# A change to a kernel

A Trainium2 kernel in raw Bass. Each change is traced through the code before it is run; then its result is given, and at the end why.

## The inputs

From the reference program:

~~~python
D_MODEL = 1024
BATCH = 1
SEQ = 1024
DEPTH = 2
GRID_W = 64
CTX_LEN = 256
Q_BLOCK = 128
ROPE_BASE = 10000.0
RMS_EPS = 1e-6
LN_EPS = 1e-5
MLA_HEADS = 8
MLA_Q_LORA = 384
MLA_KV_LORA = 256
MLA_NOPE = 64
MLA_ROPE = 32
MLA_V = 64
MLA_QK = MLA_NOPE + MLA_ROPE
MLA_SCALE = MLA_QK ** -0.5
HEAD_DIM = 64
GQA_HEADS = 8
GQA_KV_HEADS = 2
GQA_GROUP = GQA_HEADS // GQA_KV_HEADS
GQA_SCALE = HEAD_DIM ** -0.5
MIX_WIDTH = MLA_HEADS * MLA_V + GQA_HEADS * HEAD_DIM
IN_SPLITS = (MLA_Q_LORA,
             MLA_Q_LORA + MLA_KV_LORA,
             MLA_Q_LORA + MLA_KV_LORA + MLA_ROPE,
             MLA_Q_LORA + MLA_KV_LORA + MLA_ROPE + GQA_HEADS * HEAD_DIM,
             MLA_Q_LORA + MLA_KV_LORA + MLA_ROPE + (GQA_HEADS + GQA_KV_HEADS) * HEAD_DIM)
IN_COLS = MLA_Q_LORA + MLA_KV_LORA + MLA_ROPE + (GQA_HEADS + 2 * GQA_KV_HEADS) * HEAD_DIM
N_GROUPS = 4
EXPERTS_PER_GROUP = 8
N_EXPERTS = N_GROUPS * EXPERTS_PER_GROUP
TOP_K = 2
D_FF_EXPERT = 512
MOE_BLOCK = 128
def setup_inputs(seed: int = 0) -> dict:
    key = jax.random.key(seed)
    ks = jax.random.split(key, 26)
    f32 = jnp.float32
    L, D = DEPTH, D_MODEL
    def nrm(k, shape, scale):
        return jax.random.normal(k, shape, f32) * scale
    return {
        "x": nrm(ks[0], (BATCH, SEQ, D), 1.0),
        "c": nrm(ks[1], (BATCH, D), 1.0),
        "ctx": nrm(ks[2], (BATCH, CTX_LEN, D), 1.0),
        "c_ctx": nrm(ks[3], (D,), 1.0),
        "w_ada": nrm(ks[4], (L, D, 6 * D), D ** -0.5),
        "b_ada": nrm(ks[5], (L, 6 * D), 0.02),
        "w_in": nrm(ks[6], (L, D, IN_COLS), D ** -0.5),
        "g_q_a": 1.0 + nrm(ks[7], (L, MLA_Q_LORA), 0.02),
        "w_q_b": nrm(ks[8], (L, MLA_Q_LORA, MLA_HEADS * MLA_QK), MLA_Q_LORA ** -0.5),
        "g_kv_a": 1.0 + nrm(ks[9], (L, MLA_KV_LORA), 0.02),
        "w_kv_b": nrm(ks[10], (L, MLA_KV_LORA, MLA_HEADS * (MLA_NOPE + MLA_V)), MLA_KV_LORA ** -0.5),
        "g_gqa_q": 1.0 + nrm(ks[11], (L, HEAD_DIM), 0.02),
        "g_gqa_k": 1.0 + nrm(ks[12], (L, HEAD_DIM), 0.02),
        "w_o": nrm(ks[13], (L, MIX_WIDTH, D), MIX_WIDTH ** -0.5 * BETA),
        "ln1_g": 1.0 + nrm(ks[14], (L, D), 0.02),
        "ln1_b": nrm(ks[15], (L, D), 0.02),
        "w_router_grp": nrm(ks[16], (L, D, N_GROUPS), D ** -0.5),
        "b_router_grp": nrm(ks[17], (L, N_GROUPS), 0.01),
        "w_router_exp": nrm(ks[18], (L, D, N_EXPERTS), D ** -0.5),
        "b_router_exp": nrm(ks[19], (L, N_EXPERTS), 0.01),
        "w_gate": nrm(ks[20], (L, N_EXPERTS, D, D_FF_EXPERT), D ** -0.5),
        "w_up": nrm(ks[21], (L, N_EXPERTS, D, D_FF_EXPERT), D ** -0.5),
        "w_down": nrm(ks[22], (L, N_EXPERTS, D_FF_EXPERT, D), D_FF_EXPERT ** -0.5 * BETA),
        "ln2_g": 1.0 + nrm(ks[23], (L, D), 0.02),
        "ln2_b": nrm(ks[24], (L, D), 0.02),
    }
def setup_inputs(seed=0):
    import zlib
    import numpy as np
    out = dict(_drawn_inputs(seed))
    spreads = {}
    factors = {'ctx': 4.284,
     'g_q_a': 8.0,
     'g_kv_a': 8.0,
     'g_gqa_q': 8.0,
     'g_gqa_k': 8.0,
     'b_router_grp': 8.0,
     'b_router_exp': 6.266}
    for name, (base, spread) in spreads.items():
        noise = np.random.default_rng([zlib.crc32(name.encode()), seed]).standard_normal(out[name].shape)
        drawn = base * np.exp(spread * noise) if base else spread * noise
        out[name] = __import__('jax').numpy.asarray(drawn.astype(out[name].dtype))
    for name, factor in factors.items():
        out[name] = (out[name] * factor).astype(out[name].dtype)
    return out
~~~

## The kernel

This version passes the check below. Parts that the changes do not touch are left out, as marked.

~~~python
import numpy as np
import concourse.bass as bass
from concourse import mybir
from contextlib import ExitStack, contextmanager
F32 = mybir.dt.float32
I32 = mybir.dt.int32
F32R = mybir.dt.float32r
ALU = mybir.AluOpType
ACT = mybir.ActivationFunctionType
AX = mybir.AxisListType
P = 128
D = 1024
# ... lines 13 to 15 left out
KC = D // P
# ... lines 17 to 31 left out
G_ALL = H_GQA + H_KV
Z_V = Z_G + G_ALL * HD
Z_ALL = Z_V + H_KV * HD
NGRP, PER, NE, TOPK, FF = 4, 8, 32, 2, 512
# ... lines 36 to 39 left out
AD_N, AD_Q, AD_K, AD_BUF = 1024, 256, 2, 4
# ... lines 41 to 46 left out
        self.eng, self.sem, self.base, self.n = eng, sem, 0, 0
# ... lines 48 to 66 left out
def projections(nc, A, S, C, R, layer):
# ... lines 68 to 70 left out
    with ExitStack() as cx:
        new_semaphore = cx.enter_context(semaphores(nc))
        def sb(name, shape, dt=F32):
            return cx.enter_context(nc.sbuf_tensor(f"{name}{layer}", shape, dt))
        def sem(name, start=1):
            return new_semaphore(f"{name}{layer}", start)
# ... lines 77 to 84 left out
        hT = sb("hT", [P, KC, P])
# ... lines 86 to 89 left out
        rstd = sb("rstd", [P, 2 + G_ALL])
# ... lines 91 to 108 left out
        tp = [cx.enter_context(nc.psum_tensor(f"tp{b}_{layer}", [P, 4, P], F32)) for b in range(2)]
# ... lines 110 to 121 left out
        else:
# ... lines 123 to 134 left out
            gate_loaded, late_gate = sem("gate_loaded", 0), sem("late_gate", 0)
            y_first, y_used, c_step, mv_ready = sem("y_first"), sem("y_used"), sem("c_step"), sem("mv_ready")
            c_rstd, c_centered, x_ready, x_stored = sem("c_rstd"), sem("c_centered"), sem("x_ready"), sem("x_stored")
            c_veps, c_used = sem("c_veps"), sem("c_used")
        w_loaded, x_loaded, z_loaded = sem("w_loaded"), sem("x_loaded"), [sem(f"z_loaded{n}", 0) for n in range(3)]
        prep = sem("prep", 0)
        t_full, freed, hi_done = sem("t_full"), [sem("freed0"), sem("freed1")], sem("hi_done")
# ... lines 142 to 147 left out
        block = cx.enter_context(nc.Block())
# ... lines 149 to 157 left out
        def _(sp):
# ... lines 159 to 221 left out
        def _(pool):
            def gather(t):
                pool.dma_start(cy[:, :, :], S["y_s"].rearrange("(t p k) n -> t p k n", p=P, k=TOPK)[t]).then_inc(y_loaded, 16)
            def spread(t):
                pool.wait_ge(mv_ready, t + 2)
                nc.gpsimd.tensor_tensor(cveps[:, :], cmv[:, 1:2], C["eps"][:, 15:16], ALU.add).then_inc(c_veps, 1)
                pool.wait_ge(c_veps, t + 2)
                nc.gpsimd.tensor_tensor(crstd[:, :], cveps[:, :], C["mhalf"][:, 0:1], ALU.pow).then_inc(c_rstd, 1)
            if not first_layer:
                gather(0)
            if first_layer:
# ... lines 233 to 237 left out
                bias = A["b_ada"].rearrange("l n -> (l n)").rearrange("(i j n) -> j i n", j=4, n=AD_Q)
# ... lines 239 to 253 left out
            def norm(t):
                pool.wait_ge(norm_in, t + 2)
                pool.wait_ge(act_step, 2 * t + 3)
                nc.gpsimd.tensor_tensor(ms[:, :], ms[:, :], C["eps"][:, 0:2 + G_ALL], ALU.add).then_inc(eps_added, 1)
                pool.wait_ge(eps_added, t + 2)
                nc.gpsimd.tensor_tensor(rstd[:, :], ms[:, :], C["mhalf"][:, 0:2 + G_ALL], ALU.pow).then_inc(norm_out, 1)
# ... lines 260 to 286 left out
        def _(act):
            def part_a1(t, g):
                act.wait_ge(t_full, g + 2)
                act.wait_ge(z_full, 3 * t + 1)
                for k in range(4):
                    ins = nc.scalar.activation(hT[:, k, :], tp[0][:, k, :], ACT.Identity,
                                               bias=modt[:, bass.ds(t, 1), 0, k:k + 1].rearrange("p a b -> p (a b)"),
                                               scale=modt[:, bass.ds(t, 1), 1, k:k + 1].rearrange("p a b -> p (a b)"))
# ... lines 295 to 307 left out
            def first_y(t):
                act.wait_ge(y_loaded, 16 * (t + 1))
                act.wait_ge(y_used, t + 1)
                nc.scalar.activation(cv[:, :], cy[:, 0, :], ACT.Copy,
                                     scale=R["wt"][:, 0, bass.ds(t, 1)]).then_inc(y_first, 1)
# ... lines 313 to 320 left out
            def part_a2(t):
# ... lines 322 to 329 left out
                nc.scalar.activation(qa[:, 0:3, :].rearrange("p a n -> p (a n)"), z[:, 0:QLORA], ACT.Copy,
                                     scale=rstd[:, 0:1])
                nc.scalar.activation(qa[:, 3:5, :].rearrange("p a n -> p (a n)"), z[:, QLORA:Z_KR], ACT.Copy,
                                     scale=rstd[:, 1:2]).then_inc(qa_ready, 1)
# ... lines 334 to 429 left out
        def _(dve):
# ... lines 431 to 537 left out
            def ad_take(step):
# ... lines 539 to 541 left out
                row = ad_row[:, bass.ds(step, 1), :].rearrange("p a n -> p (a n)")
# ... lines 543 to 612 left out
        def _(pe):
# ... lines 614 to 721 left out
def attention(nc, S, C, layer):
    G0 = H_MLA // 2
    first_layer = layer < DEPTH - 1
    U = []
# ... lines 726 to 728 left out
        for half in range(2):
            U.append((pair, CT + half * LT // 2, LT // 2, NT))
    LATENT = [u for u in range(len(U)) if U[u][3] == NT]
# ... lines 732 to 734 left out
    def place(u):
# ... lines 736 to 753 left out
    begun = [(v, s) for v in early for s in range(2 * U[v][2])] + [(LATENT[1], s) for s in range(2)]
# ... lines 755 to 778 left out
    with ExitStack() as cx:
        new_semaphore = cx.enter_context(semaphores(nc))
        def sb(n, shape, dt=F32):
            return cx.enter_context(nc.sbuf_tensor(f"at_{n}{layer}", shape, dt))
        def sem(n):
            return new_semaphore(f"at_{n}{layer}", 0)
# ... lines 785 to 802 left out
        k_loaded, g_loaded, v_loaded = [[sem(f"k_loaded{s}{x}") for x in range(2)] for s in range(2)], [sem(f"g_loaded{x}") for x in range(2)], sem("v_loaded")
# ... lines 804 to 808 left out
        r_full, den_taken, inv_done, ot_ready, o_stored = sem("r_full"), sem("den_taken"), sem("inv_done"), sem("ot_ready"), [sem(f"o_stored{s}") for s in range(2)]
        block = cx.enter_context(nc.Block())
# ... lines 811 to 830 left out
        def _(sp):
# ... lines 832 to 877 left out
        def _(pe):
# ... lines 879 to 981 left out
        def _(act):
# ... lines 983 to 1012 left out
            nc.scalar.activation(kl[HD:HD + 1, :, :].rearrange("p h n -> p (h n)"),
                                 ones[HD:HD + 1, :].to_broadcast([1, H_KV * NT * P]), ACT.Copy).then_inc(ones_set, 1)
# ... lines 1015 to 1027 left out
        def _(dve):
# ... lines 1029 to 1032 left out
            def accumulate(u, k):
# ... lines 1034 to 1037 left out
                if k == 1:
                    if u >= 2:
                        dve.wait_ge(r_full, u - 1)
# ... lines 1041 to 1061 left out
            dve.wait_ge(r_full, u + 1)
# ... lines 1063 to 1071 left out
        def _(pool):
            pool.wait_ge(k_loaded[0][1], 16)
            pool.wait_ge(q_loaded[2][1], 16)
            pool.dma_start(va[:, :, :], S["v_s"].rearrange("(t p) n -> p t n", p=P)).then_inc(v_loaded, 16)
            pool.dma_start(kg[:, :, :].bitcast(F32), S["k_gqa"][:, 0:H_KV, :]).then_inc(g_loaded[0], 16)
            pool.dma_start(kl[0:HD, :, :].bitcast(F32), S["k_gqa"][0:HD, H_KV:2 * H_KV, :]).then_inc(g_loaded[1], 16)
            for u in range(len(U) - 1):
                nq, s = U[u][2] * P, u % 2
                n = 2 * nq // RC
                pool.wait_ge(den_taken, u + 1)
                for h in range(2):
                    pool.dma_start(S["den_s"][s:s + 1, h * nq:(h + 1) * nq], den[VD * h:VD * h + 1, s, 0:nq]).then_inc(den_kept, 16)
                pool.wait_ge(den_kept, 32 * (u + 1))
                pool.dma_start(dc[0:n, s, :], S["den_s"][s, 0:2 * nq].rearrange("(p b) -> p b", b=RC)).then_inc(dc_loaded, 16)
                pool.wait_ge(inv_done, u + 1)
                pool.dma_start(S["inv_s"][s, 0:2 * nq].rearrange("(p b) -> p b", b=RC), rc[0:n, s, :]).then_inc(r_kept, 16)
                pool.wait_ge(r_kept, 16 * (u + 1))
                if u >= 2:
                    pool.wait_ge(ot_ready, u - 1)
                for h in range(2):
                    pool.dma_start(rinv[VD * h:VD * h + VD, s, 0:nq], S["inv_s"][s, h * nq:(h + 1) * nq].partition_broadcast(VD)).then_inc(r_spread, 16)
                pool.wait_ge(r_spread, 32 * (u + 1))
                if u >= 2:
                    pool.wait_ge(o_stored[s], 16 * (u // 2))
                nc.gpsimd.tensor_tensor(ot[:, s, 0:U[u][2], :].rearrange("p a n -> p (a n)"), raw[:, s, 0:nq],
                                        rinv[:, s, 0:nq], ALU.mult).then_inc(ot_ready, 1)
def norm_steps(nc, dve, ch, u, stats, mv, rs_wait, gain, bias, out, filler):
# ... lines 1099 to 1102 left out
    rstd = rs_wait(nc.vector.bn_aggr(mv[:, :], stats[:, :, :]))
    ch.link(nc.vector.tensor_scalar(u[:, :], u[:, :], mv[:, 0:1], rstd, ALU.subtract, ALU.mult))
    ch.link(nc.vector.tensor_tensor(u[:, :], u[:, :], gain, ALU.mult))
    return nc.vector.tensor_tensor(out, u[:, :], bias, ALU.add)
def pool_rstd(nc, pool, C, mv, veps, rstd, mv_ready, eps_done, rstd_ready, t):
    pool.wait_ge(mv_ready, t + 2)
# ... lines 1109 to 1115 stand in the diff
    streams = (0, 1) if n_ctx else (1,)
    NR = NGRP + NE
    WP = 4
    PK = KC // WP
    name = f"{layer}"
    with ExitStack() as cx:
        new_semaphore = cx.enter_context(semaphores(nc))
        def sb(n, shape, dt=F32):
            return cx.enter_context(nc.sbuf_tensor(f"mr_{n}_{name}", shape, dt))
        def sem(n):
            return new_semaphore(f"mr_{n}_{name}", 0)
# ... lines 1127 to 1131 left out
        bc = sb("bc", [P, 2, 3, D])
        ln = sb("ln", [P, 2, D])
# ... lines 1134 to 1139 left out
        x1 = sb("x1", [P, D])
        hs = sb("hs", [P, D])
        h = sb("h", [P, D])
        hT = sb("hT", [P, KC, P])
        stats = sb("stats", [P, 2, 6])
# ... lines 1145 to 1163 stand in the diff
            return ap.rearrange("(t p) n -> t p n", p=P)[t + first]
        @block.sync
        def _(sp):
            def load(t):
                sp.dma_start(ot[:, t % 2], S["o_s"][t + first]).then_inc(o_loaded[t % 2], 16)
            load(0)
            for p in range(WP):
# ... lines 1171 to 1176 stand in the diff
        @block.gpsimd
        def _(pool):
            def rows(part, n, done):
                c0 = layer * 6 * D + part * D
                for stream in streams:
                    pool.dma_start(bc[:, stream, n, :], S["ada"][stream, c0:c0 + D].partition_broadcast(P)).then_inc(done, 16)
            rows(2, 0, gate_loaded)
            pool.dma_start(ln[:, 0, :], A["ln1_g"][layer].partition_broadcast(P)).then_inc(v_loaded, 16)
            pool.dma_start(ln[:, 1, :], A["ln1_b"][layer].partition_broadcast(P)).then_inc(v_loaded, 16)
            rows(4, 2, v_loaded)
            rows(3, 1, v_loaded)
            pool.dma_start(w_r[:, :, 0:NGRP], A["w_router_grp"][layer].rearrange("(p a) n -> p a n", a=KC)).then_inc(v_loaded, 16)
            pool.dma_start(w_r[:, :, NGRP:NR], A["w_router_exp"][layer].rearrange("(p a) n -> p a n", a=KC)).then_inc(v_loaded, 16)
            pool.dma_start(b_r[:, 0:NGRP], A["b_router_grp"][layer].partition_broadcast(P)).then_inc(v_loaded, 16)
            pool.dma_start(b_r[:, NGRP:NR], A["b_router_exp"][layer].partition_broadcast(P)).then_inc(v_loaded, 16)
            for t in range(n_tiles):
                pool.wait_ge(mv_ready, t + 1)
# ... lines 1194 to 1201 stand in the diff
                act.wait_ge(o_loaded[t % 2], 16 * (t // 2 + 1))
                if t >= 2:
                    act.wait_ge(mix_full, 2 * (t - 1))
# ... lines 1205 to 1211 stand in the diff
                else:
                    src = row(S["x_s"], t)
                act.dma_start(xt[:, :], src).then_inc(x_loaded, 16)
            load_x(0)
            take_o(0)
            for p in range(WP):
                part = slice(p * PK, (p + 1) * PK)
                act.wait_ge(w_loaded[p], 16)
                nc.scalar.activation(wh[:, part, :], w_o[:, part, :], ACT.Copy).then_inc(wh_done, 1)
            take_o(1)
            for t in range(n_tiles):
                if t > 0:
# ... lines 1224 to 1238 stand in the diff
        @block.tensor
        def _(pe):
            def product(t, n, k):
                out, cols = mps[t % 2][:, n * 512:(n + 1) * 512], slice(n * 512, (n + 1) * 512)
# ... lines 1243 to 1245 left out
            def half(t, n):
                for k in range(KC):
                    ins = product(t, n, k)
                ins.then_inc(mix_full, 1)
            def turn(t):
# ... lines 1251 to 1263 stand in the diff
                    ins = nc.tensor.matmul(rp[:, 0:NR], hT[:, k, :], w_r[:, k, :], start=(k == 0), stop=(k == KC - 1))
                ins.then_inc(r_full, 1)
# ... lines 1266 to 1273 left out
            for t in range(1, n_tiles):
# ... lines 1275 to 1279 left out
                half(t, 0)
                if t == 2:
                    pe.wait_ge(v_loaded, 16 * V_LOADS)
                if t >= 2:
                    route(t - 2)
                half(t, 1)
            for t in range(n_tiles - 2, n_tiles):
                turn(t)
                route(t)
        @block.vector
        def _(dve):
# ... lines 1291 to 1299 stand in the diff
            def norm(t):
                stream = 0 if t < n_ctx else 1
                for n in range(2):
                    dve.wait_ge(mix_full, 2 * t + n + 1)
                    nc.vector.tensor_tensor(u[:, n * 512:(n + 1) * 512], mps[t % 2][:, n * 512:(n + 1) * 512],
                                            bc[:, stream, 0, n * 512:(n + 1) * 512], ALU.mult).then_inc(gated, 1)
                dve.wait_ge(gated, 2 * t + 2)
                dve.wait_ge(x_loaded, 16 * (t + 1))
# ... lines 1308 to 1311 left out
                dve.wait_ge(stats_done, 2 * t + 2)
                nc.vector.memset(filler[:, :], 0.0)
# ... lines 1314 to 1353 stand in the diff
    MAXB = nt
    with ExitStack() as cx:
        new_semaphore = cx.enter_context(semaphores(nc))
        def sb(n, shape, dt=F32):
# ... lines 1358 to 1364 stand in the diff
        m2 = sb("m2", [P, nt])
        q = sb("q", [P, nt])
# ... lines 1367 to 1376 left out
        before = sb("before", [P, nt + 1, NE])
# ... lines 1378 to 1392 left out
        nobody = sb("nobody", [P, nj])
        ids = cx.enter_context(nc.psum_tensor(f"rt_ids{layer}", [P, 512], F32))
# ... lines 1395 to 1407 stand in the diff
            nc.scalar.activation(ex[:, :, :], ex[:, :, :], ACT.Exp).then_inc(exps, 1)
            act.wait_ge(shifted, 3)
            nc.scalar.activation(e2[:, :], e2[:, :], ACT.Exp).then_inc(exps, 1)
        @block.tensor
        def _(pe):
            pe.wait_ge(cnt_ready, 2)
            nc.tensor.matmul(pp[:, 0:(nt + 1) * NE], C["ones"][:, :], before[:, :, :].rearrange("p t e -> p (t e)"), start=True, stop=False)
            nc.tensor.matmul(pp[:, 0:nt * NE], C["tri"][:, :], cnt[:, :, :].rearrange("p t e -> p (t e)"), start=False, stop=True).then_inc(prefix_done, 1)
            pe.wait_ge(slots_ready, 2)
            for k in range(TOPK):
                for t in range(nt):
                    ins = nc.tensor.matmul(ids[:, 0:nj], at_slot[:, k, t, :], in_step[:, k, t, :],
                                           start=(k == 0 and t == 0), stop=(k == TOPK - 1 and t == nt - 1))
            ins.then_inc(ids_done, 1)
        @block.vector
        def _(dve):
# ... lines 1424 to 1427 left out
            def first_equal(out, x, mx, rev, n):
                rr = r[:, :, 0:n]
                ch.link(V.tensor_tensor(rr, x, wide(mx, n), ALU.is_equal))
                ch.link(V.tensor_tensor(rr, rr, rev.unsqueeze(1).to_broadcast([P, nt, n]), ALU.mult))
                ch.link(V.tensor_reduce(q[:, :], rr, AX.X, ALU.max))
# ... lines 1433 to 1439 stand in the diff
            ch.link(V.tensor_tensor(sel[:, :, :, :], le, ohg[:, :, :].unsqueeze(3).to_broadcast([P, nt, NGRP, PER]), ALU.mult))
            ch.link(V.tensor_reduce(leg[:, :, :], sel[:, :, :, :].rearrange("p t g x -> p t x g"), AX.X, ALU.add))
            ch.link(V.tensor_reduce(m1[:, :], leg[:, :, :], AX.X, ALU.max))
            first_equal(oh[0][:, :, :], leg[:, :, :], m1[:, :], T["rev"][:, :], PER)
            ch.link(V.scalar_tensor_tensor(leg[:, :, :], oh[0][:, :, :], -BIG, leg[:, :, :], ALU.mult, ALU.add))
            ch.link(V.tensor_reduce(m2[:, :], leg[:, :, :], AX.X, ALU.max))
            V.tensor_tensor(e2[:, :], m2[:, :], m1[:, :], ALU.subtract).then_inc(shifted, 1)
            first_equal(oh[1][:, :, :], leg[:, :, :], m2[:, :], T["rev"][:, :], PER)
# ... lines 1448 to 1462 left out
            ch.link(V.tensor_tensor(R["wt"][:, 0, 0:nt], m[:, :], pstar[:, :], ALU.mult))
            ch.link(V.tensor_tensor(R["wt"][:, 1, 0:nt], R["wt"][:, 0, 0:nt], e2[:, :], ALU.mult))
# ... lines 1465 to 1471 left out
            ch.link(V.tensor_tensor(b3, nbk[:, :].unsqueeze(1).to_broadcast([P, NE, NE]), T["upto"][:, :, :], ALU.mult))
# ... lines 1473 to 1485 left out
            ch.link(V.tensor_tensor(again[:, :], T["step_no"][:, 0:nj], filled.to_broadcast([P, nj]), ALU.is_lt))
            b2 = again[:, :].rearrange("p (j s) -> p s j", s=2)[:, 0, :]
            ch.link(V.tensor_reduce(steps_half[:, :], b2, AX.X, ALU.add))
            ch.link(V.scalar_tensor_tensor(first[:, :], T["odd"][:, 0:nj], steps_half[:, 0:1], T["half"][:, 0:nj], ALU.mult, ALU.add))
            ch.link(V.tensor_tensor(again[:, :], T["step_no"][:, 0:nj], filled.to_broadcast([P, nj]), ALU.is_ge))
# ... lines 1491 to 1495 left out
            V.tensor_tensor(in_step[:, :, :, :], in_step[:, :, :, :],
                            T["row"][:, :, t0:NT].unsqueeze(3).to_broadcast([P, TOPK, nt, nj]), ALU.mult).then_inc(slots_ready, 1)
# ... lines 1498 to 1510 left out
            dve.wait_ge(ids_done, 2)
# ... lines 1512 to 1514 left out
def experts(nc, A, S, C, R, layer):
# ... lines 1516 to 1521 left out
    with ExitStack() as cx:
        new_semaphore = cx.enter_context(semaphores(nc))
        def sb(n, shape, dt=F32):
            return cx.enter_context(nc.sbuf_tensor(f"ex_{n}{layer}", shape, dt))
        def sem(n, start=1):
            return new_semaphore(f"ex_{n}{layer}", start)
# ... lines 1528 to 1539 left out
        tx = [cx.enter_context(nc.psum_tensor(f"ex_tx{b}_{layer}", [P, 4, P], F32)) for b in range(2)]
# ... lines 1541 to 1545 left out
        x_loaded = [sem(f"x_loaded{u}", 0) for u in range(2)]
# ... lines 1547 to 1552 left out
        block = cx.enter_context(nc.Block(no_gpsimd_drain=True))
# ... lines 1554 to 1556 left out
        def _(pool):
# ... lines 1558 to 1585 left out
        def _(sp):
            n = filled(sp)
            for b in range(nb):
                u = b % 2
                with sp.If(b < n):
                    for p in range(PIECES):
                        sp.wait_ge(raw_full[u][p], 16 * (b // 2 + 2))
                    sp.wait_ge(x_loaded[u], 16 * (b // 2 + 2))
                    sp.wait_ge(y_stored[u], 16 * (b // 2 + 1))
                    sp.sem_inc(y_left, 1)
        @block.tensor
        def _(pe):
# ... lines 1598 to 1659 left out
        def _(act):
            def take_x(b, k):
                act.wait_ge(x_turned, 2 * b + k + 2)
                nc.scalar.activation(xh[:, 4 * k:4 * k + 4, :], tx[k][:, :, :], ACT.Copy).then_inc(xh_done, 1)
            def high(u, p, loads, used):
# ... lines 1665 to 1668 left out
                nc.scalar.activation(wh[:, q], wr[:, u, p], ACT.Copy).then_inc(hi_done, 1)
            def take_h(b, k):
                act.wait_ge(h_turned, 2 * b + k + 2)
                nc.scalar.activation(hh[:, 2 * k:2 * k + 2, :], th[k][:, 0:2, :], ACT.Copy).then_inc(hh_done, 1)
            def out(b, u, m):
                act.wait_ge(y_full, 2 * b + m + 2)
                nc.scalar.activation(y[:, u, m * 512:(m + 1) * 512], yp[:, m * 512:(m + 1) * 512], ACT.Copy).then_inc(y_out, 1)
# ... lines 1676 to 1704 left out
        def _(dve):
            def rest_x(b, k):
                dve.wait_ge(xh_done, 2 * b + k + 2)
                nc.vector.tensor_tensor(xl[:, 4 * k:4 * k + 4, :], tx[k][:, :, :], xh[:, 4 * k:4 * k + 4, :].bitcast(F32),
                                        ALU.subtract).then_inc(xl_done, 1)
            def rest_h(b, k):
                dve.wait_ge(hh_done, 2 * b + k + 2)
                nc.vector.tensor_tensor(hl[:, 2 * k:2 * k + 2, :], th[k][:, 0:2, :], hh[:, 2 * k:2 * k + 2, :].bitcast(F32),
                                        ALU.subtract).then_inc(hl_done, 1)
            def low(b, u, p):
                q = (2 * u + p) % 4
                dve.wait_ge(hi_done, PIECES * b + p + 2)
                nc.vector.tensor_tensor(wl[:, q], wr[:, u, p], wh[:, q].bitcast(F32), ALU.subtract).then_inc(lo_done, 1)
# ... lines 1718 to 1741 left out
def combine(nc, A, S, C, R, layer, out):
    t0 = CT
    nt = NT - t0
    with ExitStack() as cx:
        new_semaphore = cx.enter_context(semaphores(nc))
        def sb(n, shape):
            return cx.enter_context(nc.sbuf_tensor(f"cb_{n}{layer}", shape, F32))
        def sem(n):
            return new_semaphore(f"cb_{n}{layer}", 0)
        y = sb("y", [P, nt, TOPK, D])
        x = sb("x", [P, nt, D])
        bc = sb("bc", [P, 3, D])
# ... lines 1754 to 1756 left out
        x2 = sb("x2", [P, 2, D])
        stats = sb("stats", [P, 2, 2, 6])
# ... lines 1759 to 1771 stand in the diff
            def spread(t):
                pool.wait_ge(mv_ready, t + 1)
# ... lines 1774 to 1792 stand in the diff
            for t in range(nt):
                sp.dma_start(y[:, t], ys[t + t0]).then_inc(y_loaded[t], 16)
            for t in range(nt):
                sp.wait_ge(x2_ready, t + 1)
                sp.dma_start(out[0].rearrange("(t p) n -> t p n", p=P)[t], x2[:, t % 2, :]).then_inc(out_stored[t % 2], 16)
            for b in range(2):
                sp.wait_ge(out_stored[b], 16 * (nt // 2))
        @block.scalar
        def _(act):
            def first_row(t):
                act.wait_ge(y_loaded[t], 16)
# ... lines 1804 to 1815 stand in the diff
            act.dma_start(bc[:, 0, :], S["ada"][1, c0:c0 + D].partition_broadcast(P)).then_inc(gate_loaded, 16)
            act.dma_start(bc[:, 1, :], A["ln2_g"][layer].partition_broadcast(P)).then_inc(norm_loaded, 16)
# ... lines 1818 to 1836 stand in the diff
                dve.wait_ge(gated, t + 1)
                dve.wait_ge(x_loaded[t], 16)
                nc.vector.scalar_tensor_tensor(w, x[:, t, :], ALPHA, w, ALU.mult, ALU.add).then_inc(added, 1)
                dve.wait_ge(added, t + 1)
                for n in range(2):
                    nc.vector.bn_stats(stats[:, t % 2, n, :], u[:, t % 2, n * 512:(n + 1) * 512]).then_inc(stats_done, 1)
# ... lines 1843 to 1856 stand in the diff
    def dram(name, shape):
        S[name] = nc.dram_tensor(name, shape, F32, kind="Internal").ap()
    dram("x_s", [NT * P, D])
    dram("h_s", [NT * P, D])
    dram("o_s", [NT, P, KC, P])
    dram("ada", [2, DEPTH * 6 * D])
    dram("q_mla", [NT, 2, QK, H_MLA, P])
    dram("q_gqa", [NT, P, H_GQA, P])
    dram("k_mla", [2, QK, H_MLA, NT * P])
    dram("k_gqa", [P, 2 * H_KV, NT * P])
    dram("v_s", [NT * P, (H_MLA + H_KV) * VD])
    dram("y_s", [NT * P * TOPK, D])
    dram("den_s", [2, 2 * 512])
    dram("inv_s", [2, 2 * 512])
    with ExitStack() as cx:
        C = {k: cx.enter_context(nc.sbuf_tensor(f"c_{k}", list(consts[k].shape), F32)) for k in CONSTS}
        C["dram"] = consts
        R = {"lg": cx.enter_context(nc.sbuf_tensor("logits", [P, NT, NGRP + NE], F32)),
             "wt": cx.enter_context(nc.sbuf_tensor("weights", [P, TOPK, NT], F32)),
             "src": cx.enter_context(nc.sbuf_tensor("row_from", [P, NJ], I32)),
             "dst": cx.enter_context(nc.sbuf_tensor("row_to", [P, NJ], I32)),
# ... lines 1878 to 1883 stand in the diff
                for k in CONSTS:
                    n = len(consts[k].shape)
                    at = (slice(None),) * n
                    sp.dma_start(C[k][at], consts[k]).then_inc(loaded, 16)
                sp.wait_ge(loaded, 16 * len(CONSTS))
        for layer in range(DEPTH):
            projections(nc, A, S, C, R, layer)
            if stop == "proj":
                return S
# ... lines 1893 to 1902 stand in the diff
        combine(nc, A, S, C, R, DEPTH - 1, out)
    return S
# ... lines 1905 to 1907 left out
def constants():
# ... lines 1909 to 1914 left out
    def all_rows(v):
        return np.ascontiguousarray(np.broadcast_to(np.asarray(v, f), (P,) + np.shape(v)))
    c["rev"] = all_rows(np.arange(PER, 0, -1))
    c["edges"] = all_rows(P * np.arange(NT))
    step = np.arange(NJ)
    c["step_no"] = all_rows(P * step)
    c["odd"] = all_rows(P * (step % 2))
    c["half"] = all_rows(P * (step // 2))
    c["place"] = (2 * i[:, None] + np.arange(2)).astype(f)
    c["slot"] = all_rows(i)
    tok = P * np.arange(NT) + i[:, None]
    c["row"] = (TOPK * tok[:, None, :] + np.arange(TOPK)[:, None] + 1).astype(f)
    e = np.arange(NE)
    c["upto"] = all_rows(e[:, None] >= e[None, :])
    pos = np.arange(SEQ)
    rc = np.stack([pos // GRID_W, pos % GRID_W]).astype(f)
    for name, dim in (("rope_mla", ROPE), ("rope_gqa", HD)):
        half = dim // 2
# ... lines 1933 to 1943 left out
def kernel(**inputs):
# ... lines 1945 to 1947 left out
    arrays, A, consts = {}, {}, {}
    for name in _INS:
        a = np.ascontiguousarray(inputs[name])
        arrays[f"in_{name}"] = a
        A[name] = nc.dram_tensor(f"in_{name}", a.shape, mybir.dt.from_np(a.dtype), kind="ExternalInput").ap()
    for name, a in constants().items():
        arrays[f"const_{name}"] = a
        consts[name] = nc.dram_tensor(f"const_{name}", a.shape, F32, kind="ExternalInput").ap()
# ... lines 1956 to 1959 left out
~~~

## The check

Each version is built for the chip and then run in the instruction-level simulator with its race detector on. The run must end, and the outputs must be finite and agree with the reference within bounds. A version can fail by a data race, a semaphore race, a deadlock, NaN or inf, wrong values, a read of memory that it has not written, or a refusal by the build. The simulator fills memory that was never written with NaN and refuses most reads of bytes that still belong to an earlier tile. The race detector takes semaphore waits and drains, with what follows from them, as order. Queue order serves between TensorE's matmuls and transposes, except in the row-tile case below; on another engine it does not order a compute instruction's write after an earlier compute instruction's read, whatever the distance. It also counts as data races, when nothing orders them, two engines on one PSUM bank and 32-partition quadrant, reads included; two matmuls from different row tiles of one tiling mode into one bank and quadrant; and two Pool instructions in which different Q7 cores both read or both write the same 16 partitions, the cores being counted from each operand's start partition. A wait on an engine's compute instruction covers its earlier compute instructions. Most reads of SBUF or PSUM bytes last written under another tensor's name are refused, padding included.

## Change 1, to the kernel above

~~~diff
--- before.py
+++ after.py
@@ -1109,7 +1109,7 @@
     nc.gpsimd.tensor_tensor(veps[:, :], mv[:, 1:2], C["eps"][:, 15:16], ALU.add).then_inc(eps_done, 1)
     pool.wait_ge(eps_done, t + 2)
     nc.gpsimd.tensor_tensor(rstd[:, :], veps[:, :], C["mhalf"][:, 0:1], ALU.pow).then_inc(rstd_ready, 1)
-def mix_and_route(nc, A, S, C, LG, layer):
+def mix_and_route(nc, A, S, C, T, LG, layer):
     first = 0 if layer < DEPTH - 1 else CT
     n_tiles = NT - first
     n_ctx = CT - first
@@ -1145,19 +1145,18 @@
         mv = sb("mv", [P, 2])
         veps = sb("veps", [P, 1])
         rstd = sb("rstd", [P, 1])
-        shift = sb("shift", [P, 1])
         filler = sb("filler", [P, 1])
         tp = [cx.enter_context(nc.psum_tensor(f"mr_tp{b}_{name}", [P, 4, P], F32)) for b in range(2)]
         mps = [cx.enter_context(nc.psum_tensor(f"mr_mp{b}_{name}", [P, D], F32)) for b in range(2)]
         rp = cx.enter_context(nc.psum_tensor(f"mr_rp_{name}", [P, 512], F32))
         w_loaded, o_loaded = [sem(f"w_loaded{p}") for p in range(WP)], [sem(f"o_loaded{b}") for b in range(2)]
         wh_done, wl_done, oh_done, ol_done = sem("wh_done"), sem("wl_done"), sem("oh_done"), sem("ol_done")
-        gate_loaded, v_loaded, x_loaded, scaled = sem("gate_loaded"), sem("v_loaded"), sem("x_loaded"), sem("scaled")
+        gate_loaded, v_loaded, x_loaded = sem("gate_loaded"), sem("v_loaded"), sem("x_loaded")
         mix_full, gated, added, stats_done = sem("mix_full"), sem("gated"), sem("added"), sem("stats_done")
-        mv_ready, eps_done, rstd_done, shift_ready = sem("mv_ready"), sem("eps_done"), sem("rstd_done"), sem("shift_ready")
-        normed, gained, x1_ready, h_scaled, h_ready = sem("normed"), sem("gained"), sem("x1_ready"), sem("h_scaled"), sem("h_ready")
+        mv_ready, eps_done, rstd_done, centered = sem("mv_ready"), sem("eps_done"), sem("rstd_done"), sem("centered")
+        folded, x1_ready, h_ready = sem("folded"), sem("x1_ready"), sem("h_ready")
         x1_stored, h_stored = sem("x1_stored"), sem("h_stored")
-        t_full, t_act, t_dve, r_full, r_taken = sem("t_full"), sem("t_act"), sem("t_dve"), sem("r_full"), sem("r_taken")
+        t_full, t_taken, r_full, r_taken = sem("t_full"), sem("t_taken"), sem("r_full"), sem("r_taken")
         V_LOADS = 2 * len(streams) + 6
         block = cx.enter_context(nc.Block())
         def row(ap, t):
@@ -1171,6 +1170,8 @@
                 part = slice(p * PK, (p + 1) * PK)
                 sp.dma_start(w_o[:, part, :], A["w_o"][layer].rearrange("(a p) n -> p a n", p=P)[:, part, :]).then_inc(w_loaded[p], 16)
             load(1)
+            for k, tile in T["tiles"].items():
+                sp.dma_start(tile[(slice(None),) * len(tile.shape)], C["dram"][k]).then_inc(T["loaded"], 16)
             for t in range(2, n_tiles):
                 sp.wait_ge(ol_done, t - 1)
                 load(t)
@@ -1194,8 +1195,6 @@
                 nc.gpsimd.tensor_tensor(veps[:, :], mv[:, 1:2], C["eps"][:, 15:16], ALU.add).then_inc(eps_done, 1)
                 pool.wait_ge(eps_done, t + 1)
                 nc.gpsimd.tensor_tensor(rstd[:, :], veps[:, :], C["mhalf"][:, 0:1], ALU.pow).then_inc(rstd_done, 1)
-                pool.wait_ge(rstd_done, t + 1)
-                nc.gpsimd.tensor_scalar(shift[:, :], mv[:, 0:1], rstd[:, 0:1], -1.0, ALU.mult, ALU.mult).then_inc(shift_ready, 1)
         @block.scalar
         def _(act):
             def take_o(t):
@@ -1205,7 +1204,11 @@
                 nc.scalar.activation(oh[:, t % 2], ot[:, t % 2], ACT.Copy).then_inc(oh_done, 1)
             def take_h(t):
                 act.wait_ge(t_full, 2 * t + 1)
-                nc.scalar.activation(hT[:, 0:4, :], tp[0][:, :, :], ACT.Copy).then_inc(t_act, 1)
+                if t > 0:
+                    act.wait_ge(r_full, t)
+                nc.scalar.activation(hT[:, 0:4, :], tp[0][:, :, :], ACT.Copy).then_inc(t_taken, 1)
+                act.wait_ge(t_full, 2 * t + 2)
+                nc.scalar.activation(hT[:, 4:8, :], tp[1][:, :, :], ACT.Copy).then_inc(t_taken, 1)
             def load_x(t):
                 if layer == 0:
                     src = A["ctx"][0].rearrange("(t p) n -> t p n", p=P)[t] if t < n_ctx else A["x"][0].rearrange("(t p) n -> t p n", p=P)[t - n_ctx]
@@ -1224,15 +1227,13 @@
                     take_h(t - 1)
                 if t + 2 < n_tiles:
                     take_o(t + 2)
-                act.wait_ge(shift_ready, t + 1)
-                nc.scalar.activation(z[:, :], u[:, :], ACT.Identity, bias=shift[:, 0:1], scale=rstd[:, 0:1]).then_inc(normed, 1)
                 if t + 1 < n_tiles:
                     act.wait_ge(added, t + 1)
                     load_x(t + 1)
+                act.wait_ge(h_ready, t + 1)
+                act.dma_start(row(S["h_s"], t), h[:, :]).then_inc(h_stored, 16)
                 act.wait_ge(x1_ready, t + 1)
                 act.dma_start(row(S["x_s"], t), x1[:, :]).then_inc(x1_stored, 16)
-                act.wait_ge(h_ready, t + 1)
-                act.dma_start(row(S["h_s"], t), h[:, :]).then_inc(h_stored, 16)
             take_h(n_tiles - 1)
             act.wait_ge(x1_stored, 16 * n_tiles)
             act.wait_ge(h_stored, 16 * n_tiles)
@@ -1251,13 +1252,12 @@
                 pe.wait_ge(h_ready, t + 1)
                 for b in range(2):
                     if t > 0:
-                        pe.wait_ge(t_act if b == 0 else t_dve, t)
+                        pe.wait_ge(t_taken, 2 * t - 1 + b)
                     for k in range(4):
                         ins = nc.tensor.transpose(tp[b][:, k, :], h[:, bass.ts(4 * b + k, P)], C["ident"][:, :])
                     ins.then_inc(t_full, 1)
             def route(t):
-                pe.wait_ge(t_act, t + 1)
-                pe.wait_ge(t_dve, t + 1)
+                pe.wait_ge(t_taken, 2 * t + 2)
                 if t > 0:
                     pe.wait_ge(r_taken, t)
                 for k in range(KC):
@@ -1291,9 +1291,6 @@
             def rest_o(t):
                 dve.wait_ge(oh_done, t + 1)
                 nc.vector.tensor_tensor(ol[:, t % 2], ot[:, t % 2], oh[:, t % 2].bitcast(F32), ALU.subtract).then_inc(ol_done, 1)
-            def take_h(t):
-                dve.wait_ge(t_full, 2 * t + 2)
-                nc.vector.tensor_copy(hT[:, 4:8, :], tp[1][:, :, :]).then_inc(t_dve, 1)
             def logits(t):
                 dve.wait_ge(r_full, t + 1)
                 nc.vector.tensor_tensor(LG[:, t + first, :], rp[:, 0:NR], b_r[:, :], ALU.add).then_inc(r_taken, 1)
@@ -1314,40 +1311,42 @@
                 nc.vector.bn_aggr(mv[:, :], stats[:, :, :]).then_inc(mv_ready, 1)
                 if t + 2 < n_tiles:
                     rest_o(t + 2)
-                dve.wait_ge(normed, t + 1)
-                if t == 0:
-                    dve.wait_ge(v_loaded, 16 * V_LOADS)
-                    for s in streams:
-                        nc.vector.tensor_scalar(bc[:, s, 2, :], bc[:, s, 2, :], 1.0, None, ALU.add).then_inc(scaled, 1)
-                    dve.wait_ge(scaled, len(streams))
-                else:
-                    dve.wait_ge(x1_stored, 16 * t)
-                nc.vector.tensor_tensor(z[:, :], z[:, :], ln[:, 0, :], ALU.mult).then_inc(gained, 1)
-                dve.wait_ge(gained, t + 1)
-                nc.vector.tensor_tensor(x1[:, :], z[:, :], ln[:, 1, :], ALU.add).then_inc(x1_ready, 1)
-                dve.wait_ge(x1_ready, t + 1)
-                nc.vector.tensor_tensor(hs[:, :], x1[:, :], bc[:, stream, 2, :], ALU.mult).then_inc(h_scaled, 1)
-                dve.wait_ge(h_scaled, t + 1)
+                dve.wait_ge(mv_ready, t + 1)
+                nc.vector.scalar_tensor_tensor(hs[:, :], u[:, :], mv[:, 0:1], bc[:, stream, 2, :], ALU.subtract, ALU.mult).then_inc(centered, 1)
+                nc.vector.scalar_tensor_tensor(z[:, :], u[:, :], mv[:, 0:1], ln[:, 0, :], ALU.subtract, ALU.mult).then_inc(centered, 1)
+                dve.wait_ge(centered, 2 * t + 2)
+                dve.wait_ge(rstd_done, t + 1)
                 if t > 0:
                     dve.wait_ge(h_stored, 16 * t)
-                nc.vector.tensor_tensor(h[:, :].rearrange("p (a q) -> p q a", a=KC), hs[:, :].rearrange("p (q a) -> p q a", a=KC),
-                                        bc[:, stream, 1, :].rearrange("p (q a) -> p q a", a=KC), ALU.add).then_inc(h_ready, 1)
+                    dve.wait_ge(t_full, 2 * t)
+                nc.vector.scalar_tensor_tensor(h[:, :].rearrange("p (a q) -> p q a", a=KC), hs[:, :].rearrange("p (q a) -> p q a", a=KC),
+                                               rstd[:, 0:1], bc[:, stream, 1, :].rearrange("p (q a) -> p q a", a=KC),
+                                               ALU.mult, ALU.add).then_inc(h_ready, 1)
+                if t > 0:
+                    dve.wait_ge(x1_stored, 16 * t)
+                nc.vector.scalar_tensor_tensor(x1[:, :], z[:, :], rstd[:, 0:1], ln[:, 1, :], ALU.mult, ALU.add).then_inc(x1_ready, 1)
+            def fold(n, s):
+                nc.vector.scalar_tensor_tensor(z[:, :], bc[:, s, 2, :], 1.0, ln[:, 1, :], ALU.add, ALU.mult).then_inc(folded, 1)
+                dve.wait_ge(folded, 3 * n + 1)
+                nc.vector.tensor_tensor(bc[:, s, 1, :], bc[:, s, 1, :], z[:, :], ALU.add).then_inc(folded, 1)
+                nc.vector.scalar_tensor_tensor(bc[:, s, 2, :], bc[:, s, 2, :], 1.0, ln[:, 0, :], ALU.add, ALU.mult).then_inc(folded, 1)
+                dve.wait_ge(folded, 3 * n + 3)
             rest_o(0)
             for p in range(WP):
                 dve.wait_ge(wh_done, p + 1)
                 part = slice(p * PK, (p + 1) * PK)
                 nc.vector.tensor_tensor(wl[:, part, :], w_o[:, part, :], wh[:, part, :].bitcast(F32), ALU.subtract).then_inc(wl_done, 1)
             rest_o(1)
+            dve.wait_ge(v_loaded, 16 * V_LOADS)
+            for n, s in enumerate(streams):
+                fold(n, s)
             dve.wait_ge(gate_loaded, 16 * len(streams))
             for t in range(n_tiles):
-                if t > 0:
-                    take_h(t - 1)
                 norm(t)
                 if t > 0:
                     logits(t - 1)
-            take_h(n_tiles - 1)
             logits(n_tiles - 1)
-def routing(nc, S, C, R, layer):
+def routing(nc, S, C, tables, R, layer):
     t0 = 0 if layer < DEPTH - 1 else CT
     nt = NT - t0
     nb = n_blocks(nt)
@@ -1358,7 +1357,7 @@
             return cx.enter_context(nc.sbuf_tensor(f"rt_{n}{layer}", shape, dt))
         def sem(n, start=1):
             return new_semaphore(f"rt_{n}{layer}", start)
-        T = {k: sb(f"t_{k}", list(C["dram"][k].shape)) for k in ("rev", "edges", "upto", "odd", "half", "step_no", "slot", "place", "row")}
+        T = tables["tiles"]
         nj = nb + nb % 2 + 2
         m = sb("m", [P, nt])
         m1 = sb("m1", [P, nt])
@@ -1395,13 +1394,12 @@
         pp = cx.enter_context(nc.psum_tensor(f"rt_pp{layer}", [P, 512], F32))
         step, shifted, exps = sem("step"), sem("shifted"), sem("exps")
         cnt_ready, prefix_done = sem("cnt_ready"), sem("prefix_done")
-        slots_ready, ids_done, tables = sem("slots_ready"), sem("ids_done"), sem("tables")
+        slots_ready, ids_done, begun = sem("slots_ready"), sem("ids_done"), sem("begun", 0)
         block = cx.enter_context(nc.Block())
         LG = R["lg"][:, t0:NT, :]
         @block.sync
         def _(sp):
-            for k, tile in T.items():
-                sp.dma_start(tile[(slice(None),) * len(tile.shape)], C["dram"][k]).then_inc(tables, 16)
+            sp.sem_inc(begun, 1)
         @block.scalar
         def _(act):
             act.wait_ge(shifted, 2)
@@ -1433,7 +1431,8 @@
                 ch.link(V.tensor_tensor(out, rr, wide(q[:, :], n), ALU.is_equal))
             lg = LG[:, :, 0:NGRP]
             le = LG[:, :, NGRP:NGRP + NE].rearrange("p t (g x) -> p t g x", g=NGRP)
-            dve.wait_ge(tables, 16 * len(T) + 1)
+            dve.wait_ge(tables["loaded"], 16 * len(T) * (layer + 1))
+            dve.wait_ge(begun, 1)
             ch.link(V.tensor_reduce(m[:, :], lg, AX.X, ALU.max))
             V.tensor_tensor(ex[:, :, :], lg, wide(m[:, :], NGRP), ALU.subtract).then_inc(shifted, 1)
             first_equal(ohg[:, :, :], lg, m[:, :], T["rev"][:, PER - NGRP:PER], NGRP)
@@ -1759,13 +1758,12 @@
         mv = sb("mv", [P, 2, 2])
         veps = sb("veps", [P, 1])
         rstd = sb("rstd", [P, 2])
-        shift = sb("shift", [P, 2])
         filler = sb("filler", [P, 1])
         y_loaded, x_loaded = [sem(f"y_loaded{t}") for t in range(nt)], [sem(f"x_loaded{t}") for t in range(nt)]
         gate_loaded, norm_loaded, out_stored = sem("gate_loaded"), sem("norm_loaded"), [sem(f"out_stored{b}") for b in range(2)]
         first_done, summed, gated, added, stats_done = sem("first_done"), sem("summed"), sem("gated"), sem("added"), sem("stats_done")
-        mv_ready, eps_done, rstd_done, shift_ready = sem("mv_ready"), sem("eps_done"), sem("rstd_done"), sem("shift_ready")
-        normed, gained, x2_ready = sem("normed"), sem("gained"), sem("x2_ready")
+        mv_ready, eps_done, rstd_done = sem("mv_ready"), sem("eps_done"), sem("rstd_done")
+        centered, x2_ready = sem("centered"), sem("x2_ready")
         block = cx.enter_context(nc.Block())
         @block.gpsimd
         def _(pool):
@@ -1774,19 +1772,8 @@
                 nc.gpsimd.tensor_tensor(veps[:, :], mv[:, t % 2, 1:2], C["eps"][:, 15:16], ALU.add).then_inc(eps_done, 1)
                 pool.wait_ge(eps_done, t + 1)
                 nc.gpsimd.tensor_tensor(rstd[:, t % 2:t % 2 + 1], veps[:, :], C["mhalf"][:, 0:1], ALU.pow).then_inc(rstd_done, 1)
-                pool.wait_ge(rstd_done, t + 1)
-                nc.gpsimd.tensor_scalar(shift[:, t % 2:t % 2 + 1], mv[:, t % 2, 0:1], rstd[:, t % 2:t % 2 + 1], -1.0,
-                                        ALU.mult, ALU.mult).then_inc(shift_ready, 1)
-            pool.wait_ge(norm_loaded, 32)
-            spread(0)
-            for t in range(nt - 1):
-                pool.wait_ge(normed, t + 1)
-                nc.gpsimd.tensor_tensor(z[:, t % 2, :], z[:, t % 2, :], bc[:, 1, :], ALU.mult).then_inc(gained, 1)
-                spread(t + 1)
-                pool.wait_ge(gained, t + 1)
-                if t >= 2:
-                    pool.wait_ge(out_stored[t % 2], 16 * (t // 2))
-                nc.gpsimd.tensor_tensor(x2[:, t % 2, :], z[:, t % 2, :], bc[:, 2, :], ALU.add).then_inc(x2_ready, 1)
+            for t in range(nt):
+                spread(t)
         @block.sync
         def _(sp):
             ys = S["y_s"].rearrange("(t p k) n -> t p k n", p=P, k=TOPK)
@@ -1804,12 +1791,6 @@
                 if t >= 2:
                     act.wait_ge(summed, t - 1)
                 nc.scalar.activation(v[:, t % 2, :], y[:, t, 0, :], ACT.Copy, scale=R["wt"][:, 0, t:t + 1]).then_inc(first_done, 1)
-            def norm(t):
-                act.wait_ge(shift_ready, t + 1)
-                if t >= 2:
-                    act.wait_ge(x2_ready, t - 1)
-                nc.scalar.activation(z[:, t % 2, :], u[:, t % 2, :], ACT.Identity, bias=shift[:, t % 2:t % 2 + 1],
-                                     scale=rstd[:, t % 2:t % 2 + 1]).then_inc(normed, 1)
             c0 = layer * 6 * D + 5 * D
             xs = S["x_s"].rearrange("(t p) n -> t p n", p=P)
             act.dma_start(x[:, 0, :], xs[t0]).then_inc(x_loaded[0], 16)
@@ -1818,19 +1799,14 @@
             act.dma_start(bc[:, 2, :], A["ln2_b"][layer].partition_broadcast(P)).then_inc(norm_loaded, 16)
             for t in range(1, nt):
                 act.dma_start(x[:, t, :], xs[t0 + t]).then_inc(x_loaded[t], 16)
-            first_row(0)
             for t in range(nt):
-                if t + 1 < nt:
-                    first_row(t + 1)
-                norm(t)
+                first_row(t)
         @block.vector
         def _(dve):
             dve.wait_ge(gate_loaded, 16)
-            for t in range(nt):
+            def stats_of(t):
                 w = u[:, t % 2, :]
                 dve.wait_ge(first_done, t + 1)
-                if t >= 2:
-                    dve.wait_ge(normed, t - 1)
                 nc.vector.scalar_tensor_tensor(w, y[:, t, 1, :], R["wt"][:, 1, t:t + 1], v[:, t % 2, :], ALU.mult, ALU.add).then_inc(summed, 1)
                 dve.wait_ge(summed, t + 1)
                 nc.vector.tensor_tensor(w, w, bc[:, 0, :], ALU.mult).then_inc(gated, 1)
@@ -1843,14 +1819,21 @@
                 dve.wait_ge(stats_done, 2 * t + 2)
                 nc.vector.memset(filler[:, :], 0.0)
                 nc.vector.bn_aggr(mv[:, t % 2, :], stats[:, t % 2, :, :]).then_inc(mv_ready, 1)
-            t = nt - 1
-            dve.wait_ge(normed, t + 1)
+            def norm(t):
+                dve.wait_ge(mv_ready, t + 1)
+                nc.vector.scalar_tensor_tensor(z[:, t % 2, :], u[:, t % 2, :], mv[:, t % 2, 0:1], bc[:, 1, :], ALU.subtract, ALU.mult).then_inc(centered, 1)
+                dve.wait_ge(centered, t + 1)
+                dve.wait_ge(rstd_done, t + 1)
+                if t >= 2:
+                    dve.wait_ge(out_stored[t % 2], 16 * (t // 2))
+                nc.vector.scalar_tensor_tensor(x2[:, t % 2, :], z[:, t % 2, :], rstd[:, t % 2:t % 2 + 1], bc[:, 2, :], ALU.mult, ALU.add).then_inc(x2_ready, 1)
+            stats_of(0)
             dve.wait_ge(norm_loaded, 32)
-            nc.vector.tensor_tensor(z[:, t % 2, :], z[:, t % 2, :], bc[:, 1, :], ALU.mult).then_inc(gained, 1)
-            dve.wait_ge(gained, t + 1)
-            dve.wait_ge(out_stored[t % 2], 16 * (t // 2))
-            dve.wait_ge(x2_ready, t)
-            nc.vector.tensor_tensor(x2[:, t % 2, :], z[:, t % 2, :], bc[:, 2, :], ALU.add).then_inc(x2_ready, 1)
+            for t in range(nt):
+                norm(t)
+                if t + 1 < nt:
+                    stats_of(t + 1)
+TABLES = ("rev", "edges", "upto", "odd", "half", "step_no", "slot", "place", "row")
 CONSTS = ("ident", "tri", "ones", "mhalf", "eps")
 def backbone(nc, A, consts, out, stop=None):
     S = {}
@@ -1878,6 +1861,7 @@
              "wi": cx.enter_context(nc.sbuf_tensor("piece_of", [P, 2, NJ], I32)),
              "blk": cx.enter_context(nc.sbuf_tensor("blocks", [P, NJ + 1], I32))}
         loaded = cx.enter_context(nc.semaphore("consts_loaded"))
+        tables_loaded = cx.enter_context(nc.semaphore("tables_loaded"))
         with nc.Block() as block:
             @block.sync
             def _(sp):
@@ -1893,10 +1877,12 @@
             attention(nc, S, C, layer)
             if stop == "attn":
                 return S
-            mix_and_route(nc, A, S, C, R["lg"], layer)
-            if stop == "mix":
-                return S
-            routing(nc, S, C, R, layer)
+            with ExitStack() as tx:
+                tables = {"loaded": tables_loaded, "tiles": {k: tx.enter_context(nc.sbuf_tensor(f"t_{k}{layer}", list(consts[k].shape), F32)) for k in TABLES}}
+                mix_and_route(nc, A, S, C, tables, R["lg"], layer)
+                if stop == "mix":
+                    return S
+                routing(nc, S, C, tables, R, layer)
             if stop == "route":
                 return S
             experts(nc, A, S, C, R, layer)
~~~

### Trace

1. Hunks in order.
- `mix_and_route` gains `T`, and tile `shift` goes. `scaled`, `normed`, `gained`, `h_scaled`, `shift_ready`, `t_act` and `t_dve` go; `centered`, `folded` and `t_taken` come.
- SP queues nine table DMAs that increment `T["loaded"]`. Pool loses the `shift` op.
- ACT takes both halves of `hT` (`tp[0]`, `tp[1]`), loses the Identity pass, and stores `h` before `x1`.
- PE counts `t_taken`.
- DVE gains `fold` and four `scalar_tensor_tensor` per tile, and loses `take_h`.
- `routing` takes tables from the caller, with a new `begun`.
- `combine`: normalisation moves from ACT and Pool to DVE.
- `backbone`: `tables_loaded`, and table tiles living over mix and routing.

2. Arithmetic of `fold`. Per stream, `z=(bc2+1)*ln1`, `bc1+=z`, `bc2=(bc2+1)*ln0`. `rows(4,2)` puts the scale in bc2, `rows(3,1)` the shift in bc1; ln0 is the gain, ln1 the bias. Then `h=(u-mean)*bc2*rstd+bc1` equals ((u-mean)*rstd*g+b)*(1+s)+shift, and `x1=(u-mean)*g*rstd+b`. Both equal the old results up to rounding.

3. Is `fold` ordered? `v_loaded` is waited at 16*V_LOADS. The DMAs number 2 (ln), 2 per stream and 4 for the router, so 2*streams+6: exact.
   For n=0 the wait `folded, 1` puts z's write before op 2 and op 1's read of bc2 before op 3's write. `folded, 3` covers op 2's read of z before the next fold, which ends at 6. In layer 1, streams are (1,) and enumerate gives n=0. No DVE access depends on queue order.

4. DVE tile t in mix. Own-engine order gives no safety for write after read, so each buffer is checked.
- `u`: both reads increment `centered`, waited at 2t+2; tile t+1's gated writes follow.
- `hs` and `z`: read by the h and x1 ops of tile t. The next writes follow `dve.wait_ge(mv_ready, t + 2)`, met by a `bn_aggr` later than those reads, so they are covered.
- `mv`: DVE reads are covered by `centered`. Pool reads it in the veps op, which precedes the rstd op; DVE waits `rstd_done, t + 1` before the next `bn_aggr`.
- `stats`: `bn_aggr`'s read is covered by the wait on `mv_ready, t + 1`.
- `rstd`: Pool's next write waits `mv_ready, t + 2`, from a `bn_aggr` after x1(t). `veps` is rewritten after the same wait, which follows DVE's wait on `rstd_done`.
- `h`: readers are the store (`h_stored, 16 * t`) and the transposes (`t_full, 2 * t`), both waited.
- `x1`: only the store reads it now; `x1_stored, 16 * t` is waited.

5. Legality. Every input of the new stt operations lies in SBUF from partition 0, with pointer scalars of shape [P,1] in F32. The Trainium skill's quadrant hazard on VectorE needs two SBUF inputs starting in different quadrants, which is absent here. Immediate scalars in this instruction already occur (`ALPHA`, `-BIG`). The rearranged h view has two free dimensions, and routing already uses such operands with it.

6. `hT` and the transposes. ACT's `t_taken` is 2t+1 after the first copy and 2t+2 after the second. PE's turn(t) waits 2t-1+b: for t=1, 1 before tp[0] and 2 before tp[1], exactly the copies of tile 0. Route(0) waits 2; route(9) in layer 0 waits 20.
   ACT's rewrite of `hT` waits `r_full, t`, so route(t-1) has finished reading. Each tp is 4*128*4=2048 bytes, a bank of its own; ACT reads a bank only after its `t_full`. The Trainium skill makes a shared bank and quadrant at one time a collision on PSUM; these waits exclude that.

7. Can the new waits form a cycle? The PE loop lines that place turn are partly omitted. The printed tail turns and routes n_tiles-2 and n_tiles-1, while route(t-2) sits in trip t, so the earlier turn belongs to the lagged trips.
   DVE's `t_full, 2 * t` in norm(t) replaces a removed DVE `take_h(t - 1)`, which waited for the same 2t before norm(t) even began. That wait now comes later, so it is weaker.
   ACT trip t: take_h(t-1) needs `t_full` 2t and `r_full` t-1. Route(t-2) needs `t_taken` 2t-2, from ACT trip t-1, and `r_taken` t-2, from logits(t-3) after norm(t-2). Turn(t-1) needs `h_ready` t and `t_taken` up to 2t-2. All are older.
   In the middle, t=4: take_h(3) needs t_full 8, r_full 3; turn(3) needs h_ready 4, t_taken 5 then 6, from take_h(2). Last, layer 0: norm(9) needs t_full 18, made by turn(8) in the tail; route(8) needs t_taken 18 from ACT trip 9. Logits(8) follows norm(9), and route(9)'s `r_taken, 9` follows that. No cycle.

8. ACT's order of stores. DVE emits h_ready and then x1_ready, and ACT waits in that order. DVE's x1(t) needs x1_stored 16t from ACT trip t-1. That trip waits for nothing in tile t. It closes.

9. Space. Tables per partition: upto 4096, slot 512, row 80, edges 40, rev 32, place 8, and three NJ rows of a few hundred bytes: about 5.5 KB. The printed mix tiles, with 4 KB rows and the 32 KB of `w_o` and of each of its two parts, come to about 181 KB if the omitted tiles have the shapes their uses need. Constants add a few KB, against about 208 KB usable per the Trainium skill on SBUF. The margin is well above 5 KiB.

10. Tables' lifetime. The tiles `t_*` are allocated before mix and freed after routing, so no mix or routing tensor overlays them. SP writes all nine under that name; routing waits `16 * len(T) * (layer + 1)`: 144, then 288. `tables_loaded` belongs to backbone, and each layer adds 144. All increments of layer 0 are demanded before layer 1 begins, and DMAs sharing the semaphore are waited at their full total. No partial count is used.
    Could a table read precede its load? `dve.wait_ge(tables["loaded"], ...)` stands before the first reduction and thus before `first_equal` with `rev`.

11. `begun`. The removed wait on `tables` asked for one more than the DMA sum, the start value. Now SP increments `begun` from 0 once and DVE waits 1. The other routing waits follow DVE's chain (`shifted`, `cnt_ready`, `slots_ready`). How the helper sets start values is in omitted lines; the printed replacement keeps DVE behind SP.

12. `combine` order. DVE runs stats_of(0), norm(0), stats_of(1), ..., norm(7).
- Pool's spread(t+1) waits `mv_ready, t + 2`, and DVE issues that `bn_aggr` after its own wait on `rstd_done, t + 1`, so `veps` is safe.
- `rstd[t%2]` is rewritten after mv_ready t+3, behind norm(t)'s read.
- `u`, `z`, `mv` and `stats` alternate, with waits on `centered` and `mv_ready` between uses.
- ACT's `v` waits `summed, t - 1`.
- `x2`: t=2 waits out_stored[0] 16, t=7 waits out_stored[1] 48, stores 1, 3 and 5. SP finally waits 64 on each.
- `norm_loaded, 32` comes before norm(0), so both bc rows are present.
  Removed Pool waits guarded only Pool's own removed reads of bc and z.

13. Weighing. No fault was found. The riskiest new access is ACT's rewrite of all of `hT`; `act.wait_ge(r_full, t)` closes it, with `t_taken` 2t+2 guarding the reader. The rewrite of `h` is closed by `t_full, 2 * t`. The remaining doubt is in omitted PE lines and the semaphore helper. The forecast is a pass.

Verdict before the run: it passes the check (chance of passing: 88 in 100).

### Result

The version passed the check. It also gave the right result on a Trainium2 chip.

## Why change 1 passed

A near version failed with a semaphore race:

~~~text
SemaphoreRace: DVE (I-7750) increments semaphore 103:rt_shifted0 from 2 to 3 and is not ordered after Activation (I-7689)'s wait for it >= 2, which can be met by SP (I-7679) (incremented it to 1) and also by this update: on hardware the wait may pass after either.
~~~

From that version to this one:

~~~diff
--- before.py
+++ after.py
@@ -1395,7 +1395,10 @@
         step, shifted, exps = sem("step"), sem("shifted"), sem("exps")
         cnt_ready, prefix_done = sem("cnt_ready"), sem("prefix_done")
-        slots_ready, ids_done = sem("slots_ready"), sem("ids_done")
+        slots_ready, ids_done, begun = sem("slots_ready"), sem("ids_done"), sem("begun", 0)
         block = cx.enter_context(nc.Block())
         LG = R["lg"][:, t0:NT, :]
+        @block.sync
+        def _(sp):
+            sp.sem_inc(begun, 1)
         @block.scalar
         def _(act):
@@ -1430,4 +1433,5 @@
             le = LG[:, :, NGRP:NGRP + NE].rearrange("p t (g x) -> p t g x", g=NGRP)
             dve.wait_ge(tables["loaded"], 16 * len(T) * (layer + 1))
+            dve.wait_ge(begun, 1)
             ch.link(V.tensor_reduce(m[:, :], lg, AX.X, ALU.max))
             V.tensor_tensor(ex[:, :, :], lg, wide(m[:, :], NGRP), ALU.subtract).then_inc(shifted, 1)
~~~

The place easiest to break is the start of `routing`. Semaphores made there with the default `start=1` begin with an SP increment, as the message shows for `rt_shifted0`. ACT's `act.wait_ge(shifted, 2)` means that increment plus DVE's first.

The old `dve.wait_ge(tables, 16 * len(T) + 1)` counted a `tables` semaphore with its own start value, fed by SP's DMAs inside `routing`, so DVE stood behind SP. The new wait on `tables["loaded"]` can be met by loads issued in `mix_and_route`, and does not put DVE behind SP's start increments in `routing`.

In the near version, without `begun`, DVE could increment `shifted` before SP. The message implies it: DVE (I-7750), in its second increment, raises it from 2 to 3, unordered after Activation's wait (I-7689), which SP (I-7679) or that update can meet.

`sp.sem_inc(begun, 1)` with `dve.wait_ge(begun, 1)` restores the order: `begun` starts at 0, so DVE cannot pass before SP's increment. That this increment follows the start increments rests on the omitted helper and on the pass. The rule, one wait met by different increments, comes from the message. Wrong output on a chip from the near version: not run.

The trace in hindsight. Step 11 decided the case: it linked the removed `+ 1` to the start value and closed it with `begun`. It did not spell out which `shifted` increments would race, and step 13 ranked the rewrite of `hT` as the riskiest place instead.

One sentence of step 12 is false: the Pool waits removed from `combine` did not guard only reads of `bc` and `z`. The wait on `rstd_done` stood before Pool's read of `rstd` for `shift`, and the wait on `out_stored` before its write of `x2`. Both accesses have left Pool, and DVE now waits on both semaphores, so the verdict is not touched. The recounts hold: 144 and 288 for the tables, 2t-1+b for the transposes, 48 and 64 for `out_stored`.

Steps 7 and 11 rested on left-out lines (part of the PE loop, the semaphore helper), and step 9 on shapes not printed. The passing run settles all three: there was no deadlock, no shortage of space and no semaphore race.

To carry over. When a change replaces a wait that also counted a semaphore's start value, check that some wait still puts the consumer engine behind the start increments of the other semaphores it increments, or puts each increment that a wait did not count behind that wait.
